# A change to a kernel

A Trainium2 kernel in raw Bass. Each change is traced through the code before it is run; then its result is given, and at the end why.

## The inputs

From the reference program:

~~~python
D_MODEL = 1024
BATCH = 1
SEQ = 512
DEPTH = 1
EPS = 1e-6
POOL_WINDOWS = (2, 4, 8, 16)
POOL_GROUPS = 4
POOL_WIDTH = D_MODEL // 2
POOL_GROUP_DIM = POOL_WIDTH // POOL_GROUPS
DN_HEADS = 8
DN_HEAD_DIM = 128
DN_WIDTH = DN_HEADS * DN_HEAD_DIM
CONV_WIDTH = 4
CHUNK = 64
PEER_HEADS = 8
N_KEYS = 128
N_EXPERTS = N_KEYS * N_KEYS
PEER_TOPK = 16
PEER_HALF = 128
PEER_QUERY_DIM = 2 * PEER_HALF
PEER_BLOCK = 64
SPLIT_POINTS = (
    POOL_WIDTH,
    POOL_WIDTH + 3 * DN_WIDTH,
    POOL_WIDTH + 4 * DN_WIDTH,
    POOL_WIDTH + 4 * DN_WIDTH + DN_HEADS,
    POOL_WIDTH + 4 * DN_WIDTH + 2 * DN_HEADS,
    POOL_WIDTH + 4 * DN_WIDTH + 2 * DN_HEADS + D_MODEL,
)
IN_COLS = POOL_WIDTH + 4 * DN_WIDTH + 2 * DN_HEADS + 2 * D_MODEL
HEAD_DIM = 64
NSA_HEADS = 8
NSA_KV_HEADS = 2
SWA_HEADS = 8
SWA_KV_HEADS = 2
CMP_BLOCK = 32
CMP_STRIDE = 16
CMP_HIDDEN = 256
SLC_BLOCK = 64
N_SELECT = 16
NSA_WINDOW = 512
SWA_WINDOW = 128
Q_BLOCK = 128
RMS_EPS = 1e-6
NEG = -1e30
def setup_inputs(seed=0):
    out = dict(first_inputs(seed))
    for name, value in second_inputs(seed + 1).items():
        if name != "x":
            out[name + "_2"] = value
    return out
def setup_inputs(seed=0):
    import zlib
    import numpy as np
    out = dict(_drawn_inputs(seed))
    spreads = {}
    factors = {'b_ada_2': 4.03, 'g_post_2': 2.67, 'pe_cmp_k_2': 64.0, 'pe_cmp_v_2': 8.0}
    for name, (base, spread) in spreads.items():
        noise = np.random.default_rng([zlib.crc32(name.encode()), seed]).standard_normal(out[name].shape)
        drawn = base * np.exp(spread * noise) if base else spread * noise
        out[name] = __import__('jax').numpy.asarray(drawn.astype(out[name].dtype))
    for name, factor in factors.items():
        out[name] = (out[name] * factor).astype(out[name].dtype)
    return out
~~~

## The kernel

This version passes the check below. Parts that the changes do not touch are left out, as marked.

~~~python
import numpy as np
import concourse.bass as bass
from concourse import mybir
from contextlib import ExitStack
D = 1024
S = 512
P = 128
KT = D // P
TT = S // P
HEADS = 8
HD = 128
TOPK = 16
RING = 8
EPS = 1e-6
EXPERTS_A = 128
GROUP = 4
BLOCK_T = 64
# ... lines 18 to 36 left out
STREAM = {}
# ... lines 38 to 41 left out
    STREAM[_n] = _at
    _at += _w
N_STREAM = _at
class Steps:
    def __init__(self, sem, names):
        self.sem, self.names = sem, names
    def done(self, rnd, name):
        return rnd * len(self.names) + self.names.index(name) + 1
def program(nc, x_in, stream, params_in, consts_in, keys_in, out):
# ... lines 51 to 56 stand in the diff
            return ctx.enter_context(nc.sbuf_tensor(name, [P, cols], dt))
        def sem(name):
            return ctx.enter_context(nc.semaphore(name))
# ... lines 60 to 62 left out
        acts = sb("acts", 2 * KT * S)
        ring_at = -(-nc.sbuf_base // 32) * 32
        ring = sb("ring", RING * 1024)[:, :].rearrange("p (s n) -> p s n", s=RING)
        RS = sb("rstd", S)
        small = sb("small", 1024)
        work_at = -(-nc.sbuf_base // 32) * 32
        work = sb("work", 31600)
        ps = ctx.enter_context(nc.psum_tensor("ps", [P, 8, 512], f32))
        def const(name):
            a, w = CONST[name]
            return consts[:, a:a + w]
        def param(name):
# ... lines 75 to 80 stand in the diff
            v = base[:, at:at + n]
            if len(dims) == 1:
                return v
            names = "abcd"[:len(dims)]
            return v.rearrange(f"p ({' '.join(names)}) -> p {' '.join(names)}", **dict(zip(names, dims)))
        def over(ap, axis, n):
            v = ap.unsqueeze(axis)
            shape = list(v.shape)
            shape[axis] = n
            return v.broadcast_to(shape)
        XT = view(acts, 0, KT, S)
        XN = view(acts, KT * S, KT, S)
        class Region:
            def __init__(self, base, at=0):
                self.base, self.at = base, at
            def take(self, *dims):
                v = view(self.base, self.at, *dims)
                self.at += int(np.prod(dims))
                return v
        sm = Region(small)
        w32 = sm.take(KT)
        ea, beta, a_in, sp_a, sp_b = sm.take(8), sm.take(TT, 8), sm.take(TT, 8), sm.take(TT, 8), sm.take(TT, 8)
        g_log, gc, egc, nbeg = sm.take(TT, 8), sm.take(TT, 8), sm.take(TT, 8), sm.take(TT, 8)
        mod, g_eff = sm.take(24), sm.take(KT)
# ... lines 105 to 107 left out
        zero_exp, zero_v, zero_w, rtok, RS16 = sm.take(8), sm.take(8), sm.take(8), sm.take(TT), sm.take(16)
# ... lines 109 to 126 left out
        r2 = Region(work)
        QP, keys = r2.take(16, S), r2.take(16, P)
        SC, SC2, CAND, CAND2 = r2.take(2, TT, P), r2.take(TT, P), r2.take(TT, 128), r2.take(TT, 128)
        BITS = r2.take(4, 512)
        CAND_FLAT = CAND.rearrange("p c n -> p (c n)")
        V1, I1, I1F = r2.take(TT, 16, TOPK), r2.take(TT, 16, TOPK), r2.take(TT, 16, TOPK)
        TOP, POS, PF = r2.take(TT, 8, TOPK), r2.take(TT, 8, TOPK), r2.take(2, TT, 8, TOPK)
# ... lines 134 to 159 stand in the diff
        r5 = Region(work)
        QA, ZZ, GT2, KD = r5.take(8, S), r5.take(8, S), r5.take(16, S), r5.take(3, 2, S)
        at2 = r5.at
        SQ1 = view(work, 0, KT, S)
        Z_HI, Z_LO = split_at("delta_hi", work_at, 0, KT, S), split_at("delta_lo", work_at, 24 * S, KT, S)
# ... lines 165 to 174 left out
        w_loaded = [sem(f"w_loaded_{s}") for s in range(RING)]
        tile_done = sem("tile_done")
        bank_free = [sem(f"bank_free_{b}") for b in range(4)]
# ... lines 178 to 203 left out
        sc_done, sc_ready, topk_done, cand_ready = (sem(n) for n in (
# ... lines 205 to 207 left out
        turned, turned_read = sem("turned"), sem("turned_read")
        onehot_a, onehot_b, gated_a = sem("onehot_a"), sem("onehot_b"), sem("gated_a")
        ada_rows, ada_turned = sem("ada_rows"), sem("ada_turned")
        token_mm, gate_out = sem("token_mm"), sem("gate_out")
# ... lines 212 to 218 stand in the diff
        dup_done, xc_ready, cb_ready = sem("dup_done"), sem("xc_ready"), sem("cb_ready")
        v_ready, hid_ready, kv_done, kc_ready = sem("v_ready"), sem("hid_ready"), sem("kv_done"), sem("kc_ready")
# ... lines 221 to 235 left out
        def key_cols(kind, i):
            if kind == "cmp":
                return NC_CMP, 0
# ... lines 239 to 247 stand in the diff
            return v.rearrange("p (a s n) -> p a s n", s=2, n=2 ** level)[:, :, side, :]
        IN_TILES, DN_TILES, IN2_TILES, OUT_TILES = 52, 16, 41, 16
        SPLIT_BEFORE = {STREAM["w_in"]: 0, STREAM["dn_up"]: IN_TILES, STREAM["w_in_2"]: IN_TILES + DN_TILES,
                        STREAM["o_nsa"]: IN_TILES + DN_TILES + IN2_TILES}
# ... lines 252 to 254 left out
        @block.sync
        def _(sp):
# ... lines 257 to 269 stand in the diff
        def _(pool):
            g_ = nc.gpsimd
            count = [0]
            def link(ins):
                count[0] += 1
                ins.then_inc(g_chain, 1)
                pool.wait_ge(g_chain, count[0])
# ... lines 277 to 279 left out
            for g in range(4):
                pool.wait_ge(bank_free[g], 1)
                src = XA[:, g, :]
                for x in range(g + 1):
                    dst = pool_tmp[:, x % 2, :]
# ... lines 285 to 293 left out
            for r in range(HEADS // 2):
# ... lines 295 to 314 left out
                for l in range(1, LEVELS):
                    def lk(p, h, s):
# ... lines 317 to 322 left out
                        g_.tensor_tensor(s.lk, s.df, over(m, 1, TT), ALU.mult).then_inc(dG[p].sem, 1)
# ... lines 324 to 326 left out
            for d in range(KT):
                pool.wait_ge(bank_free[d % 4], (60 + d) // 4 + 1)
                g_.tensor_tensor(XN[:, d, :], GT[:, d, :], GT[:, 8 + d, :], ALU.add).then_inc(merged, 1)
            for h in range(8):
# ... lines 331 to 336 left out
                g_.tensor_tensor(CAND[:, :, 64:112].rearrange("p c (a b) -> p c a b", a=12),
                                 over(a[:, :, 4:16], 3, 4), over(b[:, :, 0:4], 2, 12), ALU.add).then_inc(cand_ready, 1)
            with pool.Fori(0, S // 16) as j:
                for u in range(0, 16, 4):
                    pool.wait_ge(onehot_a, j * 4 + (u // 4 + 1))
                    rows = ONE_A[:, u:u + 4, :]
# ... lines 343 to 355 stand in the diff
                pool.wait_ge(w_done, i * 8 + 8)
                load(i * 2 + 3, 1)
            for m in range(124, 129):
                pool.wait_ge(bank_free[m % 4], m // 4 + 1)
# ... lines 360 to 374 left out
            for d in range(KT):
                pool.wait_ge(bank_free[(137 + d) % 4], (137 + d) // 4 + 1)
                g_.tensor_tensor(XN[:, d, :], GT2[:, d, :], GT2[:, 8 + d, :], ALU.add).then_inc(merged, 1)
            pool.wait_ge(dup_done, 64)
        @block.scalar
        def _(act):
            def link(ins):
                a_count[0] += 1
                ins.then_inc(a_chain, 1)
                act.wait_ge(a_chain, a_count[0])
            a_count = [0]
            def take(m, dst, func):
                return nc.scalar.activation(dst, ps[:, m % 4, :], func)
# ... lines 388 to 530 left out
            for t in range(DN_TILES):
                act.wait_ge(tile_done, nd + t + 1)
# ... lines 533 to 537 left out
                else:
                    d = t - KT
                    act.wait_ge(bank_free[d % 4], (68 + d) // 4 + 1)
# ... lines 541 to 543 left out
            for hz in range(17):
                if hz < 16:
                    act.wait_ge(tile_done, STREAM["query"] + hz + 1)
                    take(76 + hz, QP[:, hz, :], ACT.Copy).then_inc(bank_free[hz % 4], 1)
                if hz:
                    q = hz - 1
                    act.wait_ge(sc_done, q + 1)
                    if q >= 2:
# ... lines 552 to 638 stand in the diff
                act.wait_ge(final_part, k + 1)
                square(k, XT, XN)
            root(3)
            n0 = STREAM["w_in_2"]
# ... lines 643 to 647 left out
            for u in range(16):
                act.wait_ge(tile_done, n0 + u + 1)
                tile_high(n0, u + 2, W_HI2)
                take(92 + u, QA[:, u, :] if u < 8 else ZZ[:, u - 8, :], ACT.Copy if u < 8 else ACT.Silu)\
                    .then_inc(bank_free[u % 4], 1)
            with act.Fori(0, 2) as i:
                for u in range(8):
                    act.wait_ge(tile_done, i * 8 + (n0 + 17 + u))
                    tile_high(n0, 18 + u, W_HI2, i)
                    take(108 + u, GT2[:, ds(i * 8 + u, 1), :].rearrange("p o t -> p (o t)"), ACT.Sigmoid)\
                        .then_inc(bank_free[u % 4], 1)
            for u in range(5):
                act.wait_ge(tile_done, n0 + 33 + u)
# ... lines 661 to 677 left out
            def exps(u):
                kind, h = UNITS[u]
                par = u % 3
# ... lines 681 to 689 left out
            def copies(u):
                kind, h = UNITS[u]
                par = u % 2
# ... lines 693 to 734 left out
        def _(dve):
            v = nc.vector
            count = [0]
            def link(ins):
                count[0] += 1
                ins.then_inc(v_chain, 1)
                dve.wait_ge(v_chain, count[0])
# ... lines 742 to 946 left out
            for q in range(16):
                dve.wait_ge(sc_ready, q + 1)
                top16([SC[:, q % 2, c, :] for c in range(TT)], [SC2[:, c, :] for c in range(TT)],
                      [V1[:, c, q, :] for c in range(TT)], [i1u[:, c, q, :] for c in range(TT)], topk_done)
                if q % 2 == 0 and q:
                    pick(q // 2 - 1)
# ... lines 953 to 958 stand in the diff
            bits = [BITS[:, x, :].bitcast(u32) for x in range(4)]
            for dst, op, n in zip(bits, (ALU.logical_shift_right,) * 2 + (ALU.bitwise_and,) * 2, (4, 2, 12, 3)):
                last = v.tensor_scalar(dst, flat, n, None, op)
            link(last)
# ... lines 963 to 970 left out
            for z in range(2):
                rank = PF[:, z, :, :, :].rearrange("p c h k -> p (c h) k")
                idx = I1F.rearrange("p c (h z) j -> p (c h) z j", z=2)[:, :, z, :]
                for j in range(TOPK):
                    v.scalar_tensor_tensor(PICK[z][:, j, :].rearrange("p (n k) -> p n k", k=TOPK), rank, float(j),
                                           over(idx[:, :, j], 2, TOPK), ALU.is_equal, ALU.mult).then_inc(picked, 1)
            dve.wait_ge(ge_ready, 1)
# ... lines 978 to 1052 stand in the diff
            for k in range(KT):
                v.tensor_scalar(XN[:, k, :], XN[:, k, :], mod[:, k:k + 1], None, ALU.add).then_inc(norm_part, 1)
            n0 = STREAM["w_in_2"]
            for t in range(2):
                tile_low(n0, t, W_HI2)
# ... lines 1058 to 1065 left out
            dve.wait_ge(tile_done, STREAM["v_tok"] + 4)
# ... lines 1067 to 1072 left out
            def scale(u):
                kind, h = UNITS[u]
                par = u % 3
# ... lines 1076 to 1100 left out
            def factors(u):
                kind, h = UNITS[u]
                par = u % 3
# ... lines 1104 to 1157 left out
        def _(pe):
            def mm(o, lhsT, rhs, start=True, stop=True):
                return nc.tensor.matmul(o, lhsT, rhs, start=start, stop=stop, skip_group_check=True)
            def weights(n):
                pe.wait_ge(w_loaded[n % RING], 16 * (n // RING + 1))
                return ring[:, n % RING, :]
# ... lines 1164 to 1169 left out
            def three(o, wh, wl, xh, xl, first, last):
                mm(o, wh, xh, first, False)
                mm(o, wh, xl, False, False)
                return mm(o, wl, xh, False, last)
            def project_split(n0, t, m, j, wh, x, i=None):
# ... lines 1175 to 1178 left out
                for k in range(KT):
                    if i is None:
                        pe.wait_ge(xn_lo, 8 * j + k + 1)
                    ks = slice(k * P, (k + 1) * P)
# ... lines 1183 to 1193 left out
            def project_half_split(n0, t, m, k0):
                s = (n0 + t) % RING
                pe.wait_ge(tile_lo, SPLIT_BEFORE[n0] + t + 1)
                for o in range(2):
                    pe.wait_ge(bank_free[(m + o) % 4], (m + o) // 4)
                    for k in range(4):
                        pe.wait_ge(xn_lo, 8 * X_ATTN + k0 + k + 1)
                        ks = slice(o * 512 + k * P, o * 512 + (k + 1) * P)
# ... lines 1202 to 1215 left out
            n0 = STREAM["w_in"]
# ... lines 1217 to 1228 left out
            for c in range(TT):
                cs = slice(c * P, (c + 1) * P)
                for k in range(KT):
                    ks = slice(k * 16, (k + 1) * 16)
# ... lines 1233 to 1322 left out
            for hz in range(17):
                if hz < 16:
                    project(STREAM["query"] + hz, 76 + hz, XN)
                if hz:
                    q = hz - 1
                    pe.wait_ge(bank_free[(76 + q) % 4], (76 + q) // 4 + 1)
                    if q >= 4:
                        pe.wait_ge(sc_ready, q - 3)
# ... lines 1331 to 1338 stand in the diff
                    for c in range(TT):
# ... lines 1340 to 1406 stand in the diff
            for t in range(5):
                project_split(n0, t, 92 + t, X_IN2, W_HI2, (X_HI2, X_LO))
            with pe.Fori(0, 4) as i:
                for u in range(8):
                    project_split(n0, 5 + u, 97 + u, X_IN2, W_HI2, (X_HI2, X_LO), i)
            for j in range(4):
                t, n = 37 + j, STREAM["v_tok"] + j
                pe.wait_ge(tile_lo, SPLIT_BEFORE[n0] + t + 1)
# ... lines 1415 to 1421 left out
                last.then_inc(tile_done, 1)
# ... lines 1423 to 1446 left out
            def scores(u):
# ... lines 1448 to 1450 left out
                p0, t = 64 * (h % 2), h // 2 + (4 if kind == "swa" else 0)
# ... lines 1452 to 1474 left out
            def values(u):
                kind, h = UNITS[u]
                par, p0, t = u % 2, 64 * (h % 2), h // 2 + (4 if kind == "swa" else 0)
# ... lines 1478 to 1544 left out
    one = {k: v[0] for k, v in a.items()}
# ... lines 1546 to 1548 left out
    experts = [down[0]]
# ... lines 1550 to 1555 left out
    stream = np.concatenate([
        tiles(w[:, 0:4608]), tiles(w[:, 4624:6672]), half_tiles(one["w_pool_up"]), tiles(one["w_dn_up"]),
        tiles(one["w_mix_out"]), tiles(one["peer_w_query"]), tiles(one["w_ada_2"]), *experts,
        tiles(w2[:, 0:512]), tiles(w2[:, 1816:2328]), tiles(w2[:, 1304:1816]), tiles(w2[:, 2584:3096]),
        tiles(w2[:, 3096:5144]), tiles(w2[:, 512:768]), tiles(w2[:, 768:896]), tiles(w2[:, 1024:1152]),
        tiles(w2[:, 2328:2456]),
# ... lines 1562 to 1581 left out
    both = np.stack([one["peer_keys_1"], one["peer_keys_2"]], axis=1)
# ... lines 1583 to 1599 left out
~~~

## The check

Each version is built for the chip and then run in the instruction-level simulator with its race detector on. The run must end, and the outputs must be finite and agree with the reference within bounds. A version can fail by a data race, a semaphore race, a deadlock, NaN or inf, wrong values, a read of memory that it has not written, or a refusal by the build. The simulator fills memory that was never written with NaN and refuses most reads of bytes that still belong to an earlier tile.

## Change 1, to the kernel above

~~~diff
--- before.py
+++ after.py
@@ -51,6 +51,7 @@
     f32, u32 = mybir.dt.float32, mybir.dt.uint32
     ALU, ACT, AX = mybir.AluOpType, mybir.ActivationFunctionType, mybir.AxisListType
     ds = bass.ds
+    hidden_dram = nc.dram_tensor("hidden", [EXPERTS_A, P, S], f32).ap()
     gate_dram = nc.dram_tensor("gate_matrix", [S // BLOCK_T, P, EXPERTS_A, BLOCK_T], f32).ap()
     with ExitStack() as ctx:
         def sb(name, cols, dt=f32):
@@ -75,6 +76,7 @@
             a, w = PARAM[name]
             return params[:, a:a + w]
         ident, ones, upper, iota = (const(n) for n in ("ident", "ones", "upper", "iota"))
+        ADA_PART, ADA_BANK = (0, 32, 64), (2, 3, 7)
         def view(base, at, *dims):
             n = int(np.prod(dims))
             assert at + n <= base.shape[1], (at, dims)
@@ -134,26 +136,28 @@
         GSUM = r2.take(TT, 8)
         IDENT_H = nc.alloc_sbuf_tensor_at("ident_half", [P, P], mybir.dt.bfloat16, offset=work_at + 4 * r2.at)[:, :]
         r2.take(64)
-        PICK = [nc.alloc_sbuf_tensor_at(f"pick_{z}", [P, TOPK * 512], mybir.dt.bfloat16, offset=work_at + 4 * 4096 * z)[:, :]
+        PICK_AT = r2.at
+        r2.take(8192)
+        PICK = [nc.alloc_sbuf_tensor_at(f"pick_{z}", [P, TOPK * 512], mybir.dt.bfloat16, offset=work_at + 4 * (PICK_AT + 4096 * z))[:, :]
                 .rearrange("p (j n) -> p j n", j=TOPK) for z in range(2)]
         TR = Region(work, 31600 - 1536)
         I1T, I2T, GTT = TR.take(S), TR.take(S), TR.take(S)
-        r3 = Region(work)
-        ONE_A, ONE_B = r3.take(16, P), r3.take(16, P)
-        ADA_PART = (0, 32)
-        ADA_ROWS = view(work, 0, 16 * P)
-        GB = r3.take(2, EXPERTS_A, BLOCK_T)
         def split_at(name, base, at, *dims):
             t = nc.alloc_sbuf_tensor_at(name, [P, int(np.prod(dims))], mybir.dt.float32r, offset=base + 4 * at)
             return view(t, 0, *dims)
-        UH, UL = split_at("up_hi", work_at, 0, GROUP, 1024), split_at("up_lo", work_at, 4096, GROUP, 1024)
-        WH, WL = (split_at("act_hi", work_at, 8192, 2, GROUP, S), split_at("act_lo", work_at, 12288, 2, GROUP, S))
-        GG = view(work, 16384, 2, 8, GROUP, BLOCK_T)
-        XH, XL = split_at("x_hi", work_at, 20480, KT, S), split_at("x_lo", work_at, 24576, KT, S)
-        GE = view(work, 28672, 2, S)
+        XH, XL = split_at("x_hi", work_at, 0, KT, S), split_at("x_lo", work_at, 4096, KT, S)
         DH, DL = split_at("down_hi", acts_at, KT * S, 2, 1024), split_at("down_lo", acts_at, KT * S + 2048, 2, 1024)
+        r3 = Region(work, 8192)
+        ADA_ROWS = view(work, r3.at, 8 * P)
+        ONE_A, ONE_B = r3.take(16, P), r3.take(16, P)
+        GB = r3.take(2, EXPERTS_A, BLOCK_T)
+        GE = r3.take(2, S)
+        UH, UL = split_at("up_hi", work_at, 8192, 4, 1024), split_at("up_lo", work_at, 12288, 4, 1024)
+        WH, WL = split_at("act_hi", work_at, 16384, 4, S), split_at("act_lo", work_at, 18432, 4, S)
+        HD_IN = view(work, 20480, 2, GROUP, S)
+        GG = view(work, 24576, 2, 8, GROUP, BLOCK_T)
         assert SIDE == 48 * S
-        assert max(r2.at, r3.at) <= 31600 - 1536
+        assert r2.at <= 28672 and r3.at <= 31600 - 1536
         X_LO, RING_LO = split_at("xn_lo", acts_at, KT * S, KT, S), split_at("ring_lo", ring_at, 0, RING, 1024)
         X_HI1, W_HI1 = split_at("xn_hi_1", acts_at, 0, KT, S), split_at("w_hi_1", work_at, IN_HI, 2, 1024)
         BA_HI, BA_LO = split_at("ba_hi", work_at, IN_HI + 2048, KT * 16), split_at("ba_lo", work_at, IN_HI + 2176, KT * 16)
@@ -212,7 +216,11 @@
         gate_written = [sem(f"gate_written_{p}") for p in range(2)]
         gate_loaded = [sem(f"gate_loaded_{p}") for p in range(2)]
         gelu_done, w_done, y_done, acc_done = sem("gelu_done"), sem("w_done"), sem("y_done"), sem("acc_done")
-        x_hi, x_lo, split_hi, split_lo, prod_done = (sem(n) for n in ("x_hi", "x_lo", "split_hi", "split_lo", "prod_done"))
+        hidden_stored = [sem(f"hidden_stored_{p}") for p in range(2)]
+        hidden_loaded = [sem(f"hidden_loaded_{p}") for p in range(2)]
+        x_hi, x_lo, prod_done = (sem(n) for n in ("x_hi", "x_lo", "prod_done"))
+        down_hi, down_lo, up_hi, up_lo = (sem(n) for n in ("down_hi", "down_lo", "up_hi", "up_lo"))
+        ada_read = sem("ada_read")
         w_hi = sem("w_hi")
         norm_part, xn_hi, xn_lo = sem("norm_part"), sem("xn_hi"), sem("xn_lo")
         tile_hi, tile_lo, ba_hi, ba_lo = sem("tile_hi"), sem("tile_lo"), sem("ba_hi"), sem("ba_lo")
@@ -239,9 +247,9 @@
             if kind == "swa":
                 return (2 * P, (i - 1) * P) if i else (P, 0)
             return (i + 1) * P, 0
-        SPLIT_U, SPLIT_D = (6, 8, 10, 11), (4, 5, 7, 9)
-        def down_tile(g, e):
-            return STREAM["experts"] + (e if g == 0 else 8 * g - 4 + e)
+        DOWN0, UP0 = STREAM["experts"], STREAM["experts"] + EXPERTS_A
+        def up_bank(d):
+            return 7 - d
         def nth(base, later):
             return base[0] if later is None else later * base[1] + base[0]
         def pair_side(v, level, side):
@@ -257,13 +265,42 @@
             sp.wait_ge(x_part[3], 16)
             for s in range(RING):
                 sp.dma_start(ring[:, s, :], stream[s, :, :]).then_inc(w_loaded[s], 16)
-            loops = (N_STREAM - RING) // RING
-            with sp.Fori(0, loops) as i:
+            e0 = STREAM["experts"]
+            with sp.Fori(0, e0 // RING) as i:
                 for s in range(RING):
                     sp.wait_ge(tile_done, i * RING + (s + 1))
                     sp.dma_start(ring[:, s, :], stream[ds(i * RING + (RING + s), 1), :, :]
                                  .rearrange("o p n -> p (o n)")).then_inc(w_loaded[s], 16)
-            for n in range(RING * (loops + 1), N_STREAM):
+            def store_hidden(s, p):
+                sp.wait_ge(gelu_done, p * RING + (s + 1))
+                sp.dma_start(hidden_dram[ds(p * RING + s, 1), :, :].rearrange("o p t -> p (o t)"), GE[:, s % 2, :])\
+                    .then_inc(hidden_stored[s % 2], 16)
+            with sp.Fori(0, 15) as p:
+                for s in range(RING):
+                    sp.wait_ge(tile_done, p * RING + (DOWN0 + s + 1))
+                    sp.dma_start(ring[:, s, :], stream[ds(p * 16 + (e0 + 16 + s - (4 if s < 4 else 0)), 1), :, :]
+                                 .rearrange("o p n -> p (o n)")).then_inc(w_loaded[s], 16)
+                    store_hidden(s, p)
+            for s in range(RING):
+                sp.wait_ge(tile_done, DOWN0 + 120 + s + 1)
+                sp.dma_start(ring[:, s, :], stream[e0 + 8 + s + (0 if s < 4 else 4), :, :]).then_inc(w_loaded[s], 16)
+                store_hidden(s, 15)
+            with sp.Fori(0, 14) as p:
+                for s in range(RING):
+                    sp.wait_ge(tile_done, p * RING + (UP0 + s + 1))
+                    sp.dma_start(ring[:, s, :], stream[ds(p * 16 + (e0 + 24 + s + (0 if s < 4 else 4)), 1), :, :]
+                                 .rearrange("o p n -> p (o n)")).then_inc(w_loaded[s], 16)
+            for s in range(RING):
+                sp.wait_ge(tile_done, UP0 + 112 + s + 1)
+                sp.dma_start(ring[:, s, :], stream[e0 + 248 + s, :, :]).then_inc(w_loaded[s], 16)
+            n0 = STREAM["w_in_2"]
+            loops = (N_STREAM - n0) // RING
+            with sp.Fori(0, loops) as i:
+                for s in range(RING):
+                    sp.wait_ge(tile_done, i * RING + (n0 - RING + s + 1))
+                    sp.dma_start(ring[:, s, :], stream[ds(i * RING + (n0 + s), 1), :, :]
+                                 .rearrange("o p n -> p (o n)")).then_inc(w_loaded[s], 16)
+            for n in range(n0 + RING * loops, N_STREAM):
                 sp.wait_ge(tile_done, n - RING + 1)
                 sp.dma_start(ring[:, n % RING, :], stream[n, :, :]).then_inc(w_loaded[n % RING], 16)
         @block.gpsimd
@@ -343,13 +380,18 @@
                     g_.tensor_tensor(rows, rows, over(GTT[:, ds(j * 16 + u, 4)], 2, P), ALU.mult)\
                         .then_inc(gated_a, 1)
             def load(g, par):
+                pool.dma_start(HD_IN[:, par, :, :], hidden_dram[ds(g * GROUP, GROUP), :, :].rearrange("e p t -> p e t"))\
+                    .then_inc(hidden_loaded[par], 16)
                 pool.dma_start(GG[:, par, :, :, :].rearrange("p c e t -> p c (e t)"),
                                gate_dram[:, :, ds(g * GROUP, GROUP), :].rearrange("c p e t -> p c (e t)"))\
                     .then_inc(gate_loaded[par], 16)
             for par in range(2):
                 pool.wait_ge(gate_written[par], 16 * (S // BLOCK_T // 2) + 16)
+                pool.wait_ge(hidden_stored[par], 16 * 4)
             load(0, 0)
             load(1, 1)
+            for par in range(2):
+                pool.wait_ge(hidden_stored[par], 16 * 64)
             with pool.Fori(0, 15) as i:
                 pool.wait_ge(w_done, i * 8 + 4)
                 load(i * 2 + 2, 0)
@@ -552,87 +594,87 @@
                         act.wait_ge(topk_done, q - 1)
                     nc.scalar.activation(SC[:, q % 2, :, :].rearrange("p c t -> p (c t)"), ps[:, 4 + q % 4, :],
                                          ACT.Copy).then_inc(sc_ready, 1)
+                    if q < KT:
+                        nc.scalar.activation(XH[:, q, :], XN[:, q, :], ACT.Copy).then_inc(x_hi, 1)
+            nc.scalar.activation(zero_exp[:, 0:1], ea[:, 0:1], ACT.Copy).then_inc(gate_out, 4)
+            nc.scalar.activation(zero_exp[:, 1:2], ea[:, 0:1], ACT.Copy).then_inc(gate_written[0], 16)
+            nc.scalar.activation(zero_exp[:, 2:3], ea[:, 0:1], ACT.Copy).then_inc(gate_written[1], 16)
+            def high_down(a, i=None):
+                act.wait_ge(w_loaded[a % RING], nth((16 * ((DOWN0 + a) // RING + 1), 32), i))
+                if a >= 2:
+                    act.wait_ge(tile_done, nth((DOWN0 + a - 1, 16), i))
+                nc.scalar.activation(DH[:, a % 2, :], ring[:, a % RING, :], ACT.Copy).then_inc(down_hi, 1)
+            def gelu(a, i=None):
+                act.wait_ge(tile_done, nth((DOWN0 + a + 1, 16), i))
+                if a >= 2:
+                    act.wait_ge(hidden_stored[a % 2], nth((16 * (a // 2), 128), i))
+                nc.scalar.activation(GE[:, a % 2, :], ps[:, a % 2, :], ACT.Gelu).then_inc(gelu_done, 1)
+            def high_up(b, i=None):
+                act.wait_ge(w_loaded[b % RING], nth((16 * ((UP0 + b) // RING + 1), 16), i))
+                if b >= 4:
+                    act.wait_ge(tile_done, nth((UP0 + b - 3, 8), i))
+                nc.scalar.activation(UH[:, b % 4, :], ring[:, b % RING, :], ACT.Copy).then_inc(up_hi, 1)
+            def high_act(b, i=None):
+                act.wait_ge(prod_done, nth((b + 1, 8), i))
+                nc.scalar.activation(WH[:, b % 4, :], HD_IN[:, b // GROUP % 2, b % GROUP, :], ACT.Copy).then_inc(w_hi, 1)
+            act.wait_ge(x_lo, KT)
+            for a in range(2):
+                high_down(a)
             act.wait_ge(gd_ready, 1)
             nc.scalar.activation(TOP.rearrange("p c h k -> p (c h k)"), view(CAND_FLAT, 0, 512), ACT.Exp)\
                 .then_inc(ge_ready, 1)
-            nc.scalar.activation(zero_exp[:, 0:1], ea[:, 0:1], ACT.Copy).then_inc(gate_out, 4)
-            nc.scalar.activation(zero_exp[:, 1:2], ea[:, 0:1], ACT.Copy).then_inc(gate_written[0], 16)
-            nc.scalar.activation(zero_exp[:, 2:3], ea[:, 0:1], ACT.Copy).then_inc(gate_written[1], 16)
-            for n, dst in enumerate((I1T, I2T, GTT)):
-                act.wait_ge(turned, n + 1)
-                nc.scalar.activation(dst, ps[:, 4 + n, :], ACT.Copy).then_inc(turned_read, 1)
-            nc.scalar.activation(XH.rearrange("p k t -> p (k t)"), view(acts, KT * S, KT * S), ACT.Copy)\
-                .then_inc(x_hi, 1)
-            with act.Fori(0, S // BLOCK_T // 2) as cc:
+            act.wait_ge(tile_done, STREAM["ada"] + 24)
+            for p0 in ADA_PART:
+                last = nc.scalar.activation(ADA_ROWS[p0:p0 + 1, :],
+                                            ps[p0:p0 + 1, 2:4, :].rearrange("p b n -> p (b n)"), ACT.Copy)
+            last.then_inc(ada_rows, 1)
+            for a in range(8):
+                high_down(a + 2)
+                gelu(a)
+                for n, dst in enumerate((I1T, I2T, GTT)):
+                    if a == (1, 1, 2)[n]:
+                        act.wait_ge(turned, n + 1)
+                        nc.scalar.activation(dst, ps[:, 4 + n, :], ACT.Copy).then_inc(turned_read, 1)
+            with act.Fori(0, 4) as i:
                 for par in range(2):
-                    act.wait_ge(gate_written[par], cc * 16 + 16)
-                    with act.Fori(0, BLOCK_T // 16) as j:
-                        for q in range(4):
-                            act.wait_ge(token_mm, cc * (32 * 4) + j * 16 + (par * 64 + 4 * (q + 1) + 16))
-                            nc.scalar.activation(
-                                GB[:, par, :, ds(j * 16 + 4 * q, 4)],
-                                ps[:, 4 + q, :].rearrange("p (t i) -> p i t", t=4), ACT.Copy)\
+                    act.wait_ge(gate_written[par], i * 16 + 16)
+                    for x in range(8):
+                        high_down(8 + 8 * par + x + 2, i)
+                        gelu(8 + 8 * par + x, i)
+                        for u in (0, 4):
+                            t = 8 * x + u
+                            act.wait_ge(token_mm, i * 128 + (par * 64 + t + 4 + 16))
+                            nc.scalar.activation(GB[:, par, :, t:t + 4],
+                                                 ps[:, 4 + t // 4 % 4, :].rearrange("p (t i) -> p i t", t=4), ACT.Copy)\
                                 .then_inc(gate_out, 1)
-                    act.wait_ge(gate_out, cc * 32 + (16 * (par + 1) + 4))
-                    act.dma_start(gate_dram[ds(cc * 2 + par, 1), :, :, :].rearrange("o p i t -> p (o i t)"),
+                    act.wait_ge(gate_out, i * 32 + (16 * (par + 1) + 4))
+                    act.dma_start(gate_dram[ds(i * 2 + par, 1), :, :, :].rearrange("o p i t -> p (o i t)"),
                                   GB[:, par, :, :].rearrange("p i t -> p (i t)")).then_inc(gate_written[par], 16)
-            act.wait_ge(tile_done, STREAM["ada"] + 24)
-            for p0, n in zip(ADA_PART, (16, 8)):
-                last = nc.scalar.activation(ADA_ROWS[p0:p0 + 1, 0:n * P],
-                                            ps[p0:p0 + 1, 0:n // 4, :].rearrange("p b n -> p (b n)"), ACT.Copy)
-            last.then_inc(ada_rows, 1)
-            act.wait_ge(x_lo, 1)
-            e0 = STREAM["experts"]
-            def high(n, dst, freed, i):
-                act.wait_ge(w_loaded[n % RING], nth((16 * (n // RING + 1), 32), i))
-                if freed is not None:
-                    act.wait_ge(tile_done, nth((freed + 1, 16), i))
-                nc.scalar.activation(dst, ring[:, n % RING, :], ACT.Copy).then_inc(split_hi, 1)
-            def high_down(g, e, i=None):
-                n = down_tile(g, e)
-                freed = n - 2 if e >= 2 else (down_tile(g - 1, e + 2) if g else None)
-                high(n, DH[:, e % 2, :], freed, i)
-            def high_up(g, e, i=None):
-                n = e0 + 8 * g + 8 + e if g < 31 else e0 + 252 + e
-                high(n, UH[:, e, :], n - 8 if 0 < g < 31 else (n - 4 if g == 31 else None), i)
-            def acts_of(g, e, i=None):
-                act.wait_ge(tile_done, nth((down_tile(g, e) + 1, 16), i))
-                if g or e >= 2:
-                    act.wait_ge(w_done, nth((4 * g + e - 1, 8), i))
-                nc.scalar.activation(GE[:, e % 2, :], ps[:, e % 2, :], ACT.Gelu).then_inc(gelu_done, 1)
-                if g == 0 and e == 0:
-                    for par in range(2):
-                        act.wait_ge(gate_written[par], 16 * (S // BLOCK_T // 2) + 16)
-                act.wait_ge(prod_done, nth((4 * g + e + 1, 8), i))
-                nc.scalar.activation(WH[:, g % 2, e, :], GE[:, e % 2, :], ACT.Copy).then_inc(w_hi, 1)
-            def step(g, i=None):
-                for e in range(GROUP):
-                    high_up(g, e, i)
-                    if e < 2:
-                        high_down(g + 1, e + 2, i)
-                    acts_of(g + 1, e, i)
-                if g < 30:
-                    for e in range(2):
-                        high_down(g + 2, e, i)
-            for e in range(2):
-                high_down(0, e)
-            for e in range(GROUP):
-                if e < 2:
-                    high_down(0, e + 2)
-                acts_of(0, e)
-            for e in range(2):
-                high_down(1, e)
-            act.wait_ge(ada_turned, 1)
-            step(0)
-            step(1)
-            with act.Fori(1, 15) as i:
-                for g in range(2, 4):
-                    step(g, i - 1)
-            step(30)
-            for e in range(GROUP):
-                high_up(31, e)
+            with act.Fori(0, 3) as i:
+                for a in range(72, 88):
+                    high_down(a + 2, i)
+                    gelu(a, i)
+            for par in range(2):
+                act.wait_ge(gate_written[par], 16 * (S // BLOCK_T // 2) + 16)
+            for a in range(120, 128):
+                if a + 2 < EXPERTS_A:
+                    high_down(a + 2)
+                gelu(a)
+                if a >= 124:
+                    high_up(a - 124)
+                    high_act(a - 124)
+            for b in range(4, 12):
+                high_up(b)
+                high_act(b)
+            with act.Fori(0, 14) as i:
+                for b in range(12, 20):
+                    high_up(b, i)
+                    high_act(b, i)
+            for b in range(124, 128):
+                high_up(b)
+                high_act(b)
             for d in range(KT):
-                act.wait_ge(acc_done, 8 * 32 + d + 1)
+                act.wait_ge(acc_done, 8 + d + 1)
                 square(d, XT, XN)
             root(2)
             for k in range(KT):
@@ -953,6 +995,15 @@
             pick(7)
             dve.wait_ge(cand_used, 8)
             dve.wait_ge(topk_done, 16)
+            def low_down(a, i=None):
+                dve.wait_ge(down_hi, nth((a + 1, 16), i))
+                v.tensor_tensor(DL[:, a % 2, :], ring[:, a % RING, :], DH[:, a % 2, :].bitcast(f32), ALU.subtract)\
+                    .then_inc(down_lo, 1)
+            dve.wait_ge(x_hi, KT)
+            for k in range(KT):
+                v.tensor_tensor(XL[:, k, :], XN[:, k, :], XH[:, k, :].bitcast(f32), ALU.subtract).then_inc(x_lo, 1)
+            for a in range(2):
+                low_down(a)
             v.tensor_copy(IDENT_H, ident).then_inc(ident_half, 1)
             link(v.tensor_copy(I1F, i1u))
             flat = posu.rearrange("p c h k -> p (c h k)")
@@ -978,75 +1029,68 @@
             link(v.tensor_reduce(GSUM, TOP, AX.X, ALU.add))
             link(v.reciprocal(GSUM, GSUM))
             v.tensor_tensor(TOP, TOP, over(GSUM, 3, TOPK), ALU.mult).then_inc(gate_ready, 1)
+            low_down(2)
+            dve.wait_ge(ada_turned, 1)
+            for bank, a, b in zip(ADA_BANK, (0, 8, 16), (8, 16, 24)):
+                last = v.tensor_tensor(mod[:, a:b], ps[:, bank, a:b], param("b_ada")[:, a:b], ALU.add)
+            last.then_inc(ada_read, 1)
+            dve.wait_ge(ada_read, 1)
+            v.scalar_tensor_tensor(g_eff, mod[:, 8:16], 1.0, param("g_pre"), ALU.add, ALU.mult)
+            for a in range(3, 10):
+                low_down(a)
             dve.wait_ge(turned_read, 3)
-            with dve.Fori(0, S // 16) as j:
-                for u in range(0, 16, 4):
-                    dve.wait_ge(token_mm, j * 16 + (u + 4))
-                    for one, key, ready in ((ONE_A, I1T, onehot_a), (ONE_B, I2T, onehot_b)):
-                        v.tensor_tensor(one[:, u:u + 4, :], over(iota, 1, 4), over(key[:, ds(j * 16 + u, 4)], 2, P),
-                                        ALU.is_equal).then_inc(ready, 1)
-            e0 = STREAM["experts"]
-            def low(index, n, hi, lo, i):
-                dve.wait_ge(split_hi, nth((index + 1, 16), i))
-                v.tensor_tensor(lo, ring[:, n % RING, :], hi.bitcast(f32), ALU.subtract).then_inc(split_lo, 1)
-            def low_down(g, e, i=None):
-                n = down_tile(g, e)
-                low(e if g == 0 else 8 * (g - 1) + SPLIT_D[e], n, DH[:, e % 2, :], DL[:, e % 2, :], i)
-            def low_up(g, e, i=None):
-                n = e0 + 8 * g + 8 + e if g < 31 else e0 + 252 + e
-                low(8 * g + SPLIT_U[e] if g < 31 else 252 + e, n, UH[:, e, :], UL[:, e, :], i)
-            def weigh(g, e, i=None):
-                if e == 0:
+            with dve.Fori(0, 4) as i:
+                for x in range(16):
+                    for u in (0, 4):
+                        t, slot = 8 * x + u, 8 * (x % 2) + u
+                        dve.wait_ge(token_mm, i * 128 + (t + 4))
+                        for one, key, ready in ((ONE_A, I1T, onehot_a), (ONE_B, I2T, onehot_b)):
+                            v.tensor_tensor(one[:, slot:slot + 4, :], over(iota, 1, 4), over(key[:, ds(i * 128 + t, 4)], 2, P),
+                                            ALU.is_equal).then_inc(ready, 1)
+                    low_down(8 + x + 2, i)
+            with dve.Fori(0, 3) as i:
+                for a in range(72, 88):
+                    low_down(a + 2, i)
+            def product(b, i=None):
+                g = b // GROUP
+                if b % GROUP == 0:
+                    dve.wait_ge(hidden_loaded[g % 2], nth((16 * (g // 2 + 1), 16), i))
                     dve.wait_ge(gate_loaded[g % 2], nth((16 * (g // 2 + 1), 16), i))
-                dve.wait_ge(gelu_done, nth((4 * g + e + 1, 8), i))
-                ge = GE[:, e % 2, :]
-                v.tensor_tensor(ge.rearrange("p (c t) -> p c t", t=BLOCK_T), ge.rearrange("p (c t) -> p c t", t=BLOCK_T),
-                                GG[:, g % 2, :, e, :], ALU.mult).then_inc(prod_done, 1)
-                dve.wait_ge(w_hi, nth((4 * g + e + 1, 8), i))
-                v.tensor_tensor(WL[:, g % 2, e, :], ge, WH[:, g % 2, e, :].bitcast(f32), ALU.subtract)\
-                    .then_inc(w_done, 1)
-            def accumulate(g, i=None):
-                n = e0 + 8 * g + 8 if g < 31 else e0 + 252
-                for d in range(KT):
-                    if d < KT - 1:
-                        dve.wait_ge(y_done, nth((7 * g + d + 1, 14), i))
-                    else:
-                        dve.wait_ge(tile_done, nth((n + 4, 16), i))
-                    dve.wait_ge(acc_done, nth((8 * g + d + 1, 16), i))
-                    v.tensor_tensor(XT[:, d, :], XT[:, d, :], ps[:, 2 + d % 4, :], ALU.add).then_inc(acc_done, 1)
-            def step(g, i=None):
-                for e in range(GROUP):
-                    low_up(g, e, i)
-                    if e < 2:
-                        low_down(g + 1, e + 2, i)
-                    weigh(g + 1, e, i)
-                if g < 30:
-                    for e in range(2):
-                        low_down(g + 2, e, i)
-                accumulate(g, i)
-            dve.wait_ge(x_hi, 1)
-            v.tensor_tensor(XL, XN, XH.bitcast(f32), ALU.subtract).then_inc(x_lo, 1)
-            for e in range(2):
-                low_down(0, e)
-            for e in range(GROUP):
-                if e < 2:
-                    low_down(0, e + 2)
-                weigh(0, e)
-            for e in range(2):
-                low_down(1, e)
-            dve.wait_ge(ada_turned, 1)
-            for bank, a, b in ((6, 0, 16), (7, 16, 24)):
-                last = v.tensor_tensor(mod[:, a:b], ps[:, bank, a:b], param("b_ada")[:, a:b], ALU.add)
-            link(last)
-            link(v.scalar_tensor_tensor(g_eff, mod[:, 8:16], 1.0, param("g_pre"), ALU.add, ALU.mult))
-            with dve.Fori(0, 15) as i:
-                for g in range(2):
-                    step(g, i)
-            step(30)
-            for e in range(GROUP):
-                low_up(31, e)
-            accumulate(31)
-            dve.wait_ge(acc_done, 8 * 32 + 8)
+                h = HD_IN[:, g % 2, b % GROUP, :].rearrange("p (c t) -> p c t", t=BLOCK_T)
+                v.tensor_tensor(h, h, GG[:, g % 2, :, b % GROUP, :], ALU.mult).then_inc(prod_done, 1)
+            def low_up(b, i=None):
+                dve.wait_ge(up_hi, nth((b + 1, 8), i))
+                v.tensor_tensor(UL[:, b % 4, :], ring[:, b % RING, :], UH[:, b % 4, :].bitcast(f32), ALU.subtract)\
+                    .then_inc(up_lo, 1)
+            def low_act(b, i=None):
+                dve.wait_ge(w_hi, nth((b + 1, 8), i))
+                v.tensor_tensor(WL[:, b % 4, :], HD_IN[:, b // GROUP % 2, b % GROUP, :], WH[:, b % 4, :].bitcast(f32),
+                                ALU.subtract).then_inc(w_done, 1)
+            for par in range(2):
+                dve.wait_ge(gate_written[par], 16 * (S // BLOCK_T // 2) + 16)
+            for a in range(120, 128):
+                if a + 2 < EXPERTS_A:
+                    low_down(a + 2)
+                if a >= 124:
+                    for step in (product, low_up, low_act):
+                        step(a - 124)
+            for b in range(4, 12):
+                for step in (product, low_up, low_act):
+                    step(b)
+            with dve.Fori(0, 14) as i:
+                for b in range(12, 20):
+                    for step in (product, low_up, low_act):
+                        step(b, i)
+            for b in range(124, 128):
+                for step in (product, low_up, low_act):
+                    step(b)
+            for d in range(KT):
+                if d < KT - 1:
+                    dve.wait_ge(y_done, d + 1)
+                else:
+                    dve.wait_ge(tile_done, UP0 + EXPERTS_A)
+                v.tensor_tensor(XT[:, d, :], XT[:, d, :], ps[:, up_bank(d), :], ALU.add).then_inc(acc_done, 1)
+            dve.wait_ge(acc_done, 8 + KT)
             norm(2, XT, XT, param("final_norm_w"), final_part)
             dve.wait_ge(final_part, KT)
             link(norm(3, XT, XN, g_eff))
@@ -1331,8 +1375,43 @@
                     for c in range(TT):
                         last = mm(ps[:, 4 + q % 4, c * P:(c + 1) * P], QP[:, q, c * P:(c + 1) * P], keys[:, q, :])
                     last.then_inc(sc_done, 1)
+            for b in range(4):
+                pe.wait_ge(bank_free[b], 23)
+            for t in range(24):
+                w = weights(STREAM["ada"] + t)
+                p0 = ADA_PART[t // 8]
+                for k in range(KT):
+                    last = mm(ps[p0:p0 + 1, 2 + t // 4 % 2, (t % 4) * P:(t % 4 + 1) * P], param("c")[:, k:k + 1],
+                              w[:, k * P:(k + 1) * P], k == 0, k == KT - 1)
+                last.then_inc(tile_done, 1)
+            def hidden(a, i=None):
+                pe.wait_ge(down_lo, nth((a + 1, 16), i))
+                if a >= 2:
+                    pe.wait_ge(gelu_done, nth((a - 1, 16), i))
+                for k in range(KT):
+                    ks = slice(k * P, (k + 1) * P)
+                    last = three(ps[:, a % 2, :], DH[:, a % 2, ks], DL[:, a % 2, ks], XH[:, k, :], XL[:, k, :],
+                                 k == 0, k == KT - 1)
+                last.then_inc(tile_done, 1)
+            def gate_tokens(x, i):
+                for u in range(8):
+                    t, slot = 8 * x + u, 8 * (x % 2) + u
+                    if u % 4 == 0:
+                        pe.wait_ge(gate_out, i * 32 + (t // 4 + 1))
+                        pe.wait_ge(gated_a, i * 32 + (t // 4 + 1))
+                        pe.wait_ge(onehot_b, i * 32 + (t // 4 + 1))
+                    mm(ps[:, 4 + t // 4 % 4, (t % 4) * P:(t % 4 + 1) * P], ONE_B[:, slot, :], ONE_A[:, slot, :])\
+                        .then_inc(token_mm, 1)
+            pe.wait_ge(x_lo, KT)
+            hidden(0)
+            pe.wait_ge(ada_rows, 1)
+            pe.wait_ge(sc_ready, 16)
+            for t in range(24):
+                p0 = ADA_PART[t // 8]
+                last = mm(ps[:, ADA_BANK[t // 8], t:t + 1], ADA_ROWS[p0:p0 + 1, (t % 8) * P:(t % 8 + 1) * P], ones[p0:p0 + 1, 0:1])
+            last.then_inc(ada_turned, 1)
+            hidden(1)
             pe.wait_ge(ident_half, 1)
-            pe.wait_ge(sc_ready, 16)
             for z, bank in ((0, 4), (1, 5)):
                 for j in range(TOPK):
                     pe.wait_ge(picked, z * TOPK + j + 1)
@@ -1340,67 +1419,46 @@
                         last = mm(ps[:, bank, c * P:(c + 1) * P], PICK[z][:, j, c * P:(c + 1) * P], IDENT_H,
                                   j == 0 and c == 0, j == TOPK - 1)
                 last.then_inc(turned, 1)
+            hidden(2)
             pe.wait_ge(gate_ready, 1)
             for c in range(TT):
                 last = nc.tensor.transpose(ps[:, 6, c * P:(c + 1) * P], TOP[:, c, :, :].rearrange("p h k -> p (h k)"), ident)
             last.then_inc(turned, 1)
+            for a in range(3, 8):
+                hidden(a)
             pe.wait_ge(turned_read, 3)
-            def gate_tokens(j):
-                for u in range(16):
-                    if u % 4 == 0:
-                        pe.wait_ge(gate_out, j * 4 + (u // 4 + 1))
-                        pe.wait_ge(gated_a, j * 4 + (u // 4 + 1))
-                        pe.wait_ge(onehot_b, j * 4 + (u // 4 + 1))
-                    mm(ps[:, 4 + u // 4, (u % 4) * P:(u % 4 + 1) * P], ONE_B[:, u, :], ONE_A[:, u, :])\
-                        .then_inc(token_mm, 1)
-            for b in range(4):
-                pe.wait_ge(bank_free[b], 23)
-            for t in range(24):
-                w = weights(STREAM["ada"] + t)
-                p0 = ADA_PART[t // 16]
-                for k in range(KT):
-                    last = mm(ps[p0:p0 + 1, t // 4 % 4, (t % 4) * P:(t % 4 + 1) * P], param("c")[:, k:k + 1],
-                              w[:, k * P:(k + 1) * P], k == 0, k == KT - 1)
+            with pe.Fori(0, 4) as i:
+                for x in range(16):
+                    hidden(8 + x, i)
+                    gate_tokens(x, i)
+            with pe.Fori(0, 3) as i:
+                for a in range(72, 88):
+                    hidden(a, i)
+            for a in range(120, 128):
+                hidden(a)
+            def expert_out(b, i=None):
+                pe.wait_ge(up_lo, nth((b + 1, 8), i))
+                pe.wait_ge(w_done, nth((b + 1, 8), i))
+                for d in range(KT):
+                    if b == 0 and d == KT - 2:
+                        pe.wait_ge(gelu_done, EXPERTS_A - 1)
+                    if b == 0 and d == KT - 1:
+                        pe.wait_ge(gelu_done, EXPERTS_A)
+                    dd = slice(d * P, (d + 1) * P)
+                    last = three(ps[:, up_bank(d), :], UH[:, b % 4, dd], UL[:, b % 4, dd], WH[:, b % 4, :], WL[:, b % 4, :],
+                                 b == 0, b == EXPERTS_A - 1)
+                    if b == EXPERTS_A - 1 and d < KT - 1:
+                        last.then_inc(y_done, 1)
                 last.then_inc(tile_done, 1)
-                gate_tokens(t)
-            with pe.Fori(24, S // 16) as j:
-                gate_tokens(j)
-            def hidden(g, i=None):
-                for e in range(GROUP):
-                    pe.wait_ge(split_lo, nth((8 * (g - 1) + SPLIT_D[e] + 1 if g else e + 1, 16), i))
-                    if g or e >= 2:
-                        pe.wait_ge(gelu_done, nth((4 * g + e - 1, 8), i))
-                    for k in range(KT):
-                        ks = slice(k * P, (k + 1) * P)
-                        last = three(ps[:, e % 2, :], DH[:, e % 2, ks], DL[:, e % 2, ks], XH[:, k, :], XL[:, k, :],
-                                     k == 0, k == KT - 1)
-                    last.then_inc(tile_done, 1)
-            def expert_out(g, i=None):
-                pe.wait_ge(split_lo, nth((8 * g + SPLIT_U[3] + 1 if g < 31 else 256, 16), i))
-                pe.wait_ge(w_done, nth((4 * g + 4, 8), i))
-                for d in range(KT):
-                    pe.wait_ge(acc_done, nth((8 * g + d + 5, 16), i))
-                    dd = slice(d * P, (d + 1) * P)
-                    for e in range(GROUP):
-                        last = three(ps[:, 2 + d % 4, :], UH[:, e, dd], UL[:, e, dd], WH[:, g % 2, e, :],
-                                     WL[:, g % 2, e, :], e == 0, e == GROUP - 1)
-                        if d == KT - 1:
-                            last.then_inc(tile_done, 1)
-                    if d < KT - 1:
-                        last.then_inc(y_done, 1)
-            hidden(0)
-            pe.wait_ge(ada_rows, 1)
-            for t in range(24):
-                p0 = ADA_PART[t // 16]
-                last = mm(ps[:, 6 + t // 16, t:t + 1], ADA_ROWS[p0:p0 + 1, (t % 16) * P:(t % 16 + 1) * P], ones[p0:p0 + 1, 0:1])
-            last.then_inc(ada_turned, 1)
-            with pe.Fori(0, 15) as i:
-                for g in range(2):
-                    hidden(g + 1, i)
-                    expert_out(g, i)
-            hidden(31)
-            expert_out(30)
-            expert_out(31)
+            pe.wait_ge(ada_read, 1)
+            pe.wait_ge(gate_out, S // 4 + 4)
+            for b in range(8):
+                expert_out(b)
+            with pe.Fori(0, 14) as i:
+                for b in range(8, 16):
+                    expert_out(b, i)
+            for b in range(120, 128):
+                expert_out(b)
             for j in (2, 3):
                 sum_squares(j, XN)
             n0 = STREAM["w_in_2"]
~~~

### Trace

1. Hunks, in order.
 - New DRAM scratch `hidden_dram`, `[128, P, S]`.
 - `ADA_PART` has three entries, `ADA_BANK=(2,3,7)`.
 - The work map changes: PICK, XH/XL, `r3`, UH/UL, WH/WL, `HD_IN`, GG, GE.
 - Semaphores added: `hidden_stored`, `hidden_loaded`, `down_*`, `up_*`, `ada_read`. Removed: `split_hi`, `split_lo`.
 - `up_bank(d) = 7 - d`, `DOWN0`, `UP0`.
 - SP: reordered stream loads plus hidden stores.
 - Pool: `load` also brings `HD_IN`.
 - ACT, DVE, PE: all downs run first (interleaved with the gate matrix), then all ups accumulate in eight banks.

2. Space and overlaps, in words per partition. `r2` runs QP/keys 10240, SC to BITS 14848, V1 to PF 19968, GSUM 20000, IDENT_H 20064, PICK to 28256, within the assert's 28672. `r3` runs ONE_A 8192, ONE_B 10240, GB 12288–28672, GE to 29696, under 30064. UH 8192, UL 12288, WH 16384, WL 18432, HD_IN 20480, GG 24576–28672. The asserts hold.

3. Does XH destroy QP early? XH[q] occupies exactly QP[q], and ACT writes it after `act.wait_ge(sc_done, q + 1)`, when PE has read QP[q]. XL[k] covers QP[8+k]; DVE writes it after `topk_done` 16, hence after all scores. DH/DL lie over XN; ACT's `act.wait_ge(x_lo, KT)` precedes the first `high_down`, and the query evacuations precede that. Both overlays are ordered.

4. Stream addresses. The tiles before the experts number 52+4+8+8+16+24 = 112, so `e0 % 8 == 0` and `a % RING` names the right slot. The first loop makes 14 trips and loads through 119: downs 0–7. In the p loop, p=0 s=0 gives e0+12, the old `down_tile(2,0)`; p=14 s=7 gives e0+247, the old `down_tile(31,3)` = 8·31−4+3 = 247. Ups: s=4 gives e0+16 (group 1), p=13 s=0 gives e0+232 (group 28), and the last block covers 248..255. Load counts: a=0 waits 16·15 (1+14 loads), b=0 waits 16·31 (1+14+15+1), and `w_in_2` starts at load 47 (31+14+1+1). Each reload waits for the tile eight earlier. These agree.

5. ADA. Rows go to banks 2 and 3 at partitions 0, 32, 64, after `bank_free` 23 on each bank (92/4). The turn writes banks 2, 3, 7, one per row tile, so the Trainium skill's rule against two row tiles in one bank is respected. Bank 7 is covered by `sc_ready` 16, banks 2 and 3 by `ada_rows`. ADA_ROWS (8192–9216) lies on keys, read by earlier PE scores, and ONE_A overwrites it after DVE's `ada_turned` wait. Bank 7 is written again by gate tokens only after `onehot_b`, which DVE raises after its `ada_read` wait. `g_eff` follows that same wait.

6. Could the three engines block each other in the first eight experts? ACT raises `down_hi` 2 before waiting `gd_ready`, and DVE's first two `low_down` need only that. PE does hidden(0), ada turn, hidden(1), two pick turns, hidden(2), gate transpose. ACT at a=1 waits `turned` 2, whose picks need DVE only. DVE's `low_down(2)` needs ACT's `high_down(2)` at a=0, which needs tile 0. At a=2 ACT waits `turned` 3, after DVE's `gate_ready`. No cycle appears.

7. Gate loop. For i=0, x=0, ACT runs high_down(10), gelu(8), then copies tokens 0 and 4; PE runs hidden(8) and eight tokens; DVE makes those one-hots, then low_down(10). For i=3, x=15, DVE reaches low_down(73), and the next loop begins at 74. The 16 initial counts of `token_mm` are in left-out lines; the offsets match the old code's. Four stores per parity bring `gate_written` to 80, the waited value.

8. Hidden round trip. GE[a%2] is rewritten after `hidden_stored` 16·(a//2); for a=2 that is store 0. One store per parity is in flight, so no later store's engines can fill a count. Pool's 16·4 covers experts 0–7, and 16·64 covers all 128 before group 2. HD_IN reuse waits `w_done` 8i+4 and 8i+8, which match `low_act` of the group's last expert. UH over ONE_A/ONE_B and UL over GB are written after `gate_written` 80, which follows every token matmul and every GB store.

9. PSUM handover from phase one to phase two. Hidden uses `ps[:, a % 2, :]`: expert 126 ends in bank 0, expert 127 in bank 1. ACT's `gelu(a)` reads that bank and raises `gelu_done` to a+1, so bank 0 is free at 127 and bank 1 at 128. PE in `expert_out(0)`: at `d == KT - 2` it does `pe.wait_ge(gelu_done, EXPERTS_A - 1)` and writes `up_bank(6)` = 7−6 = bank 1. At `d == KT - 1` it waits for 128 and writes `up_bank(7)` = bank 0. The thresholds are crossed: bank 1 is written with `start` true when only gelu(126) is known finished.

10. Does another line order gelu(127) before that write? `up_lo` 1 and `w_done` 1 come from high_up(0) and high_act(0), which ACT issues at a=124, before gelu(125..127). `gate_out` 132 and `ada_read` are earlier still. Hidden(127) is PE's own write and needs `gelu_done` only to 126. The wait for 128 comes after the whole d=6 group. So ACT's read of bank 1 by gelu(127) and PE's d=6 writes to the same bank are unordered. Delay in ACT at a=126, where high_act(2) waits for DVE's product(2), makes them able to meet. The Trainium skill says a TensorE write beside a ScalarE read in one bank × quadrant is a collision, with no arbitration.

11. The rest. Banks 7 to 2 at d=0..5 are covered by `gate_out` and `ada_read`. Accumulation across 128 experts has one open group per bank, with `b == 0` starting it. DVE reads `up_bank(d)` after `y_done` d+1 or the last tile. `acc_done` needs 8 initial counts, as the old total 8·32+8 implied. UH slot reuse waits tile b−4. None of these fails.

12. Weighing: the layout, stream order and other waits close, but step 9 leaves a PSUM bank read and written without order. That is present on every schedule as a missing edge, whether or not the times coincide. The forecast is a data race on PSUM bank 1 between gelu(127) and the first up-projection's d=6 matmuls.

Verdict before the run: it fails with a data race (chance of passing: 6 in 100).

### Result

The version failed with a data race.

~~~text
PsumBankConflict: PSUM bank conflict (core 0): Activation READ(ps) and the earlier PE WRITE(ps) both use PSUM bank 1, partitions 0-31, and nothing orders them: the earlier instruction is PE instruction #6966 and engine Activation is only synchronized with PE instructions through #6947.
Prior Instruction I-12543 :  PE Matmult wait:S[gelu_done]>=127 out=[dt.float32@ps_set+512:[[4096, 128], [1, 512]]] in=[dt.float32r@act_hi_58_set:[[2048, 128], [1, 512]], dt.float32r@up_hi_56_set+768:[[4096, 128], [1, 128]]] start_tensor_calc=True stop_tensor_calc=False tile_size=(128, 128) tile_position=(0, 0) 
Current Instruction I-2852 : ACT Activation wait:S[hidden_stored_1]>=1008 out=[dt.float32@work_set+29184:[[31600, 128], [1, 512]]] in=[dt.float32@ps_set+512:[[4096, 128], [1, 512]], 0, 1, 0] func=ActivationFunctionType.Gelu  update:S[gelu_done]++1
~~~

## Trying a fix

Step 9 found it. The message's earlier PE Matmult, carrying `gelu_done`>=127, is `expert_out(0)` at d=6, in `up_bank(6)`, bank 1. The Activation, waiting `hidden_stored_1`>=1008 = 16·63, is `gelu(127)`. Bank 1 needs count 128 before d=6; bank 0 is then covered too.

~~~diff
--- before.py
+++ after.py
@@ -1442,6 +1442,4 @@
                 for d in range(KT):
                     if b == 0 and d == KT - 2:
-                        pe.wait_ge(gelu_done, EXPERTS_A - 1)
-                    if b == 0 and d == KT - 1:
                         pe.wait_ge(gelu_done, EXPERTS_A)
                     dd = slice(d * P, (d + 1) * P)
~~~

Count 128 follows the last reads of banks 0 and 1, so d=6 and d=7 are both ordered. No cycle arises: `gelu(127)` needs tiles, stores and `product(2)`, none of which needs `expert_out(0)` to finish. The remaining risk is a hidden fault, chiefly the left-out bank of `sum_squares(2, XN)` against the DVE's final reads of all eight banks. That risk is moderate; a pass is likelier. Chance of passing: 79 in 100.

The patched version passed the check.

The run confirms that waiting for `EXPERTS_A` before d = 6 removes the fault, and shows no second one, the forecast's doubt about `sum_squares(2, XN)` included; the patched version was not run on a chip. The patch cures the fault and keeps the whole change. It drops only the unsafe overlap of d = 6 with `gelu(127)`. Bank 0's writes already waited for 128 before the patch. Another mending, in `up_bank`, could let bank 0's writes overlap `gelu(127)` by sending d = 6 to bank 0 and d = 7 to bank 1.

## Why change 1 failed

A wait that guards a PSUM bank must reach the count raised by that bank's last reader, unless another edge orders that reader before the write. The rule rests on the Trainium skill's PSUM page and on the message. Before the change no such wait was needed here: the expert hidden values used `ps[:, e % 2, :]` and `expert_out` wrote `ps[:, 2 + d % 4, :]`, so the two never shared a bank.

On a chip the results could be wrong (not run): the Trainium skill says a TensorE write beside a ScalarE read of one bank and quadrant is not arbitrated and mostly gives the reader wrong data. By the code, an early write with `start` true also overwrites the hidden values that `gelu(127)` has yet to read.

The trace in hindsight. The forecast of the trace was right. Steps 9 and 10 decided it and hold: one compares the bank with the wait, the other shuts out the remaining edges. Step 7 leans on left-out lines for the initial `token_mm` counts, as it says, and step 11 infers eight initial `acc_done` counts from the old total. The patched version keeps the layout, stream order and other waits, and the simulator found no fault in them.

To carry over. When a phase takes over PSUM banks that an earlier phase still drains, compute the bank of each guarded write and compare its wait with the count raised by that bank's last reader. If the wait falls short, look for another edge that orders that reader before the write.
